# A change to a kernel

A Trainium2 kernel in Tile. Each change is traced through the code before it is run; then its result is given, and at the end why.

## The inputs

From the reference program:

~~~python
D_MODEL = 1024
BATCH = 1
SEQ = 128
DEPTH = 2
DEC_BATCH = 1
DEC_SEQ = 512
PAST_LEN = 128
GRID_W = 64
CHUNK = 16
N_EVEN = (DEPTH + 1) // 2
N_ODD = DEPTH // 2
EPS = 1e-6
H_A = 4
DK_A = 128
DV_A = 128
H_B = 4
DK_B = 64
DV_B = 128
GLA_RANK = 16
GLA_GATE_NORM = 16.0
H_C = 8
DK_C = 128
DV_C = 128
ROPE_BASE = 10000.0
W_A = H_A * DV_A
W_B = H_B * DV_B
W_EVEN = W_A + W_B
W_ODD = H_C * DV_C
EVEN_SPLITS = [H_A * DK_A, W_A, H_A * DK_A, H_A * DK_A, W_A, H_B * DK_B, H_B * DK_B, W_B, W_B, GLA_RANK, GLA_RANK]
EVEN_SPLIT_IDX = np.cumsum(EVEN_SPLITS)[:-1].tolist()
D_IN_EVEN = int(sum(EVEN_SPLITS))
ODD_SPLIT_IDX = [H_C * DK_C, 2 * H_C * DK_C, 2 * H_C * DK_C + W_ODD]
D_IN_ODD = 2 * H_C * DK_C + 2 * W_ODD
kernel_name = "hybrid_hgrn2_gla_retention_diffusion_step"
_drawn_inputs = setup_inputs
def setup_inputs(seed: int = 0) -> dict:
    key = jax.random.key(seed)
    ks = jax.random.split(key, 24)
    f32 = jnp.float32
    nrm = lambda k, shape, s: jax.random.normal(k, shape, f32) * s
    ret_init = jnp.asarray(np.log(2.0 ** (5.0 + np.arange(H_C)) - 1.0), dtype=f32)
    return {
        "x_prompt": nrm(ks[0], (BATCH, SEQ, D_MODEL), 1.0),
        "x_sample": nrm(ks[1], (DEC_BATCH, DEC_SEQ, D_MODEL), 1.0),
        "state_hgrn": nrm(ks[2], (DEC_BATCH, N_EVEN, 2, H_A, DK_A, DV_A), 0.5),
        "state_gla": nrm(ks[3], (DEC_BATCH, N_EVEN, 2, H_B, DK_B, DV_B), 0.5),
        "state_ret": nrm(ks[4], (DEC_BATCH, N_ODD, 2, H_C, DK_C, DV_C), 1.0),
        "c": nrm(ks[5], (DEC_BATCH, D_MODEL), 1.0),
        "c_ctx": nrm(ks[6], (D_MODEL,), 1.0),
        "norm_w": 1.0 + nrm(ks[7], (DEPTH, D_MODEL), 0.02),
        "ada_w": nrm(ks[8], (DEPTH, D_MODEL, 3 * D_MODEL), 0.5 * D_MODEL ** -0.5),
        "ada_b": nrm(ks[9], (DEPTH, 3 * D_MODEL), 0.02),
        "w_in_even": nrm(ks[10], (N_EVEN, D_MODEL, D_IN_EVEN), D_MODEL ** -0.5),
        "hgrn_lb": nrm(ks[11], (N_EVEN + 1, H_A * DK_A), 0.5),
        "gla_gk_w": nrm(ks[12], (N_EVEN, 2, GLA_RANK, H_B * DK_B), GLA_RANK ** -0.5),
        "gla_gk_b": nrm(ks[13], (N_EVEN, 2, H_B * DK_B), 0.02),
        "gn_even": 1.0 + nrm(ks[14], (N_EVEN, W_EVEN), 0.02),
        "w_out_even": nrm(ks[15], (N_EVEN, W_EVEN, D_MODEL), W_EVEN ** -0.5),
        "w_in_odd": nrm(ks[16], (N_ODD, D_MODEL, D_IN_ODD), D_MODEL ** -0.5),
        "ret_decay": ret_init[None, None, :] + nrm(ks[17], (N_ODD, 2, H_C), 0.1),
        "gn_odd": 1.0 + nrm(ks[18], (N_ODD, W_ODD), 0.02),
        "w_out_odd": nrm(ks[19], (N_ODD, W_ODD, D_MODEL), W_ODD ** -0.5),
        "final_norm_w": 1.0 + nrm(ks[20], (D_MODEL,), 0.02),
    }
def setup_inputs(seed=0):
    import zlib
    import numpy as np
    out = dict(_drawn_inputs(seed))
    spreads = {}
    factors = {'state_hgrn': 8.0,
     'state_gla': 8.0,
     'gla_gk_b': 6.083,
     'gn_even': 8.0,
     'gn_odd': 8.0,
     'final_norm_w': 2.94}
    for name, (base, spread) in spreads.items():
        noise = np.random.default_rng([zlib.crc32(name.encode()), seed]).standard_normal(out[name].shape)
        drawn = base * np.exp(spread * noise) if base else spread * noise
        out[name] = __import__('jax').numpy.asarray(drawn.astype(out[name].dtype))
    for name, factor in factors.items():
        out[name] = (out[name] * factor).astype(out[name].dtype)
    return out
~~~

## The kernel

This version passes the check below.

~~~python
from collections import deque
from contextlib import ExitStack
import concourse.bass as bass
import concourse.tile as tile
from concourse import mybir
from concourse._compat import with_exitstack
F32 = mybir.dt.float32
F32R = mybir.dt.float32r
U8 = mybir.dt.uint8
I32 = mybir.dt.int32
AF = mybir.ActivationFunctionType
ALU = mybir.AluOpType
PSUM = bass.MemoryType.PSUM
D = 1024
T = 640
KC = 8
NT = 5
GROUPS = ((0, 256), (256, 384))
EPS = 1e-6
LEVELS = (1, 2, 4, 8, 16, 32, 64)
TILE_ORDER = (2, 3, 4, 0, 1)
C_AQ, C_AI, C_AFF, C_AFB, C_AG = 0, 512, 1024, 1536, 2048
C_BQ, C_BK, C_BV, C_BG, C_BL = 2560, 2816, 3072, 3584, 4096
O_Q, O_K, O_V, O_G = 0, 1024, 2048, 3072
FWD_TILES, BWD_TILES = (0, 1, 2, 3), (0, 2, 3, 4)
LOOK = 4
def group_of(t):
    return (0, t * 128) if t < 2 else (1, (t - 2) * 128)
def ap(view, off, dims):
    return bass.AP(tensor=view.tensor, offset=view.offset + off, ap=[list(view.ap[0])] + [list(d) for d in dims])
@with_exitstack
def hybrid_kernel(
    ctx: ExitStack,
    tc: tile.TileContext,
    x_prompt, x_sample, state_hgrn, state_gla, state_ret, c, c_ctx, norm_w, ada_w, ada_b,
    w_in_even, hgrn_lb, gla_gk_w, gla_gk_b, gn_even, w_out_even, w_in_odd, ret_decay, gn_odd,
    w_out_odd, final_norm_w, k_first, k_mask, k_rope, k_lag, k_ramp,
    y_prompt, y_sample, new_hgrn, new_gla, new_ret,
):
    nc = tc.nc
    V, S, G, PE, SP = nc.vector, nc.scalar, nc.gpsimd, nc.tensor, nc.sync
    MUL, ADD, SUB = ALU.mult, ALU.add, ALU.subtract
    const = ctx.enter_context(tc.tile_pool(name="const", bufs=1))
    hp = ctx.enter_context(tc.tile_pool(name="hp", bufs=1))
    wp = ctx.enter_context(tc.tile_pool(name="wp", bufs=9))
    tok = ctx.enter_context(tc.tile_pool(name="tok", bufs=12))
    misc = ctx.enter_context(tc.tile_pool(name="misc", bufs=2))
    psp = ctx.enter_context(tc.tile_pool(name="psp", bufs=8, space=PSUM))
    dram = ctx.enter_context(tc.tile_pool(name="dram", bufs=1, space=bass.MemoryType.DRAM))
    ctx.enter_context(tc.manual_schedule(engines={mybir.EngineType.PE}))
    def ps(name="ps"):
        return psp.tile([128, 512], F32, tag="ps", name=name)
    def tokt(name):
        return tok.tile([128, D], F32, tag="tok", name=name)
    def t25(name):
        return misc.tile([128, T], F32, tag="t25", name=name, bufs=3)
    x_rows = [x_prompt[0]] + [x_sample[0, 128 * i:128 * i + 128, :] for i in range(4)]
    y_rows = [y_prompt[0]] + [y_sample[0, 128 * i:128 * i + 128, :] for i in range(4)]
    bg, low_bg, clock, deferred = [], [], [0.0], deque()
    def mm(out, lhsT, rhs, share=1, **kw):
        n = 1
        for _, cnt in rhs.ap[1:]:
            n *= cnt
        clock[0] += (max(n, 256) / 2400.0 if lhsT.dtype == F32R else max(n, 128) / 600.0) / share
        PE.matmul(out, lhsT, rhs, **kw)
    def transpose(out, in_):
        clock[0] += 0.109
        PE.transpose(out, in_, ident[0:in_.shape[0], 0:in_.shape[0]])
    def add_bg(gen, delay=0.0, queue=bg):
        queue.append([gen, clock[0] + delay])
    def step(queue):
        e, late = queue[0], len(deferred) if queue is bg else 0
        try:
            e[1] = clock[0] + (next(e[0]) or 0.0)
        except StopIteration:
            queue.pop(0)
            return
        flush(late)
    def flush(n):
        for _ in range(n):
            deferred.popleft()()
    def run(gen):
        for _ in gen:
            while bg and bg[0][1] <= clock[0]:
                step(bg)
            if low_bg and low_bg[0][1] <= clock[0]:
                step(low_bg)
    def drain(left=0, queue=bg):
        while len(queue) > left:
            if queue is bg and low_bg and queue[0][1] > clock[0]:
                step(low_bg)
            clock[0] = max(clock[0], queue[0][1]) if queue is low_bg or not low_bg else clock[0] + 0.3
            if queue[0][1] <= clock[0]:
                step(queue)
        if not left and queue is bg:
            flush(len(deferred))
    cf = const.tile([128, 130], F32, name="cf")
    x_t = [tokt(f"x{t}") for t in range(NT)]
    SP.dma_start(x_t[0], x_rows[0])
    SP.dma_start(cf, k_first)
    ident, sel = cf[:, 0:128], cf[:, 128:130]
    condr = const.tile([16, 128], F32, name="condr")
    nc.scalar.dma_start(condr[0:8, :], c_ctx.rearrange("(k p) -> k p", p=128))
    nc.scalar.dma_start(condr[8:16, :], c.rearrange("o (k p) -> (o k) p", p=128))
    NV = 76
    O_NW, O_LB, O_GKB, O_AB = (0, 8), 16, 24, (28, 52)
    vrows = const.tile([NV, 128], F32, name="vrows")
    ACTQ = nc.scalar
    ACTQ.dma_start(vrows[0:16, :], norm_w.rearrange("l (k p) -> (l k) p", p=128))
    ACTQ.dma_start(vrows[16:24, :], hgrn_lb.rearrange("l (k p) -> (l k) p", p=128))
    ACTQ.dma_start(vrows[24:28, :], gla_gk_b.rearrange("o d (k p) -> (o d k) p", p=128))
    ACTQ.dma_start(vrows[28:76, :], ada_b.rearrange("l (k p) -> (l k) p", p=128))
    mask = const.tile([128, 7, 128], U8, name="mask")
    mhalf = const.tile([128, 1], F32, name="mhalf")
    V.memset(mhalf, -0.5)
    tiny = const.tile([128, 1], F32, name="tiny")
    V.memset(tiny, 1e-38)
    vecs = const.tile([128, NV], F32, name="vecs")
    condp = const.tile([128, KC, 32], F32, name="condp")
    V.memset(condp, 0.0)
    ab = [const.tile([128, 3, KC, 2], F32, name=f"ab{l}") for l in range(2)]
    def rinv(ssum, n, count):
        v = misc.tile([128, 8], F32, tag="rv", name="rv", bufs=3)
        G.tensor_scalar(v[:, :n], ssum, 1.0 / count, EPS, op0=MUL, op1=ADD)
        r = misc.tile([128, 8], F32, tag="rr", name="rr", bufs=3)
        G.tensor_tensor(r[:, :n], v[:, :n], mhalf.to_broadcast([128, n]), op=ALU.pow)
        return r
    specs, loaded, made = [], {}, [0]
    def spec(src):
        specs.append(src)
        return len(specs) - 1
    def raw_load(src):
        raw = wp.tile([128, 512], F32, tag="raw", name="raw", bufs=4)
        r3 = raw.rearrange("p (a b) -> p a b", a=src.shape[1])
        SP.dma_start(r3, src)
        return raw, r3
    def weights(i, look=None):
        while made[0] <= min(i + (LOOK if look is None else look), len(specs) - 1):
            n = made[0]
            src = specs[n]
            raw, _ = raw_load(src)
            wh = wp.tile([128, 512], F32R, tag="wh", name="wh", bufs=8)
            S.copy(wh, raw)
            wl = wp.tile([128, 512], F32R, tag="wl", name="wl", bufs=8)
            G.tensor_tensor(wl, raw, wh.bitcast(F32), op=SUB)
            loaded[n] = tuple(w.rearrange("p (a b) -> p a b", a=src.shape[1]) for w in (wh, wl))
            made[0] += 1
        return loaded[i]
    def fm_spec(w, c0):
        w3 = w.rearrange("(k p) n -> p k n", p=128)
        return [spec(w3[:, 4 * j:4 * j + 4, c0:c0 + 128]) for j in range(2)]
    def tm_spec(w, c0):
        w3 = w.rearrange("(k p) n -> p k n", p=128)
        return [spec(w3[:, j:j + 1, c0:c0 + 512]) for j in range(KC)]
    def group_split(name, g):
        n = GROUPS[g][1]
        return tuple(hp.tile([128, KC, n], F32R, tag=f"{p}{g}", name=f"{name}{p}{g}") for p in "hl")
    def three(out, wh, wl, hh, hl, first, last, swap=False):
        for n, (a, b) in enumerate(((wh, hh), (wh, hl), (wl, hh))):
            if swap:
                a, b = b, a
            mm(out, a, b, start=first and n == 0, stop=last and n == 2)
    def proj_fm(ids, act, use):
        for g in (1, 0):
            n = GROUPS[g][1]
            p = ps("pf")
            hh, hl = act[g]
            for k in range(KC):
                wh, wl = weights(ids[k // 4])
                three(p[:, :n], wh[:, k % 4, :], wl[:, k % 4, :], hh[:, k, :], hl[:, k, :], k == 0, k == KC - 1)
                if k % 2 and k < 7:
                    yield
            use(g, p)
            yield
    def proj_tm(ids, act, use, order=TILE_ORDER):
        for t in order:
            g, o = group_of(t)
            hh, hl = act[g]
            p = ps("pt")
            for k in range(KC):
                wh, wl = weights(ids[k])
                three(p, wh[:, 0, :], wl[:, 0, :], hh[:, k, o:o + 128], hl[:, k, o:o + 128],
                      k == 0, k == KC - 1, swap=True)
                if k % 2 and k < 7:
                    yield
            use(t, p)
            yield
    def ada_load(l, col, pool, **kw):
        w3 = ada_w[l].rearrange("(k p) n -> p k n", p=128)
        for h in range(2):
            t = pool.tile([128, 4, 128], F32, name="araw", **kw)
            SP.dma_start(t, w3[:, 4 * h:4 * h + 4, col:col + 128])
            yield h, t
    def ada_mm(p, n, h, w):
        for kk in range(4):
            mm(p[32 * kk:32 * kk + 32, 128 * n:128 * n + 128], condp[:, 4 * h + kk, :], w[:, kk, :],
               share=4, start=h == 0, stop=h == 1)
    def ada_finish(l, p, parts, k0, nk=None):
        nk = nk or 4 // len(parts)
        nc_ = nk * len(parts)
        row = misc.tile([128, 512], F32, tag="arow", name="arow", bufs=1)
        S.copy(row[:, 0:128 * nc_], p[:, 0:128 * nc_])
        yield 1.0
        q = ps("padv")
        for n in range(nc_):
            mm(q[:, 2 * n:2 * n + 2], row[:, 128 * n:128 * n + 128], sel, start=True, stop=True)
        qv = q[:, 0:2 * nc_].rearrange("p (s k c) -> p s k c", s=len(parts), k=nk)
        bias = vecs[:, O_AB[l]:O_AB[l] + 24].rearrange("p (s k) -> p s k", s=3)
        for i, part in enumerate(parts):
            dst = ab[l][:, part, k0:k0 + nk, :]
            V.tensor_tensor(dst, qv[:, i], bias[:, part, k0:k0 + nk].unsqueeze(2).to_broadcast([128, nk, 2]), op=ADD)
            if part == 1:
                V.tensor_scalar(dst, dst, 1.0, None, op0=ADD)
                nw = vecs[:, O_NW[l] + k0:O_NW[l] + k0 + nk]
                V.tensor_tensor(dst, dst, nw.unsqueeze(2).to_broadcast([128, nk, 2]), op=MUL)
    def ada_stream(l, groups):
        def halves():
            for parts, k0 in groups:
                nk = 4 // len(parts)
                for n in range(4):
                    col = 1024 * parts[n // nk] + 128 * (k0 + n % nk)
                    for h, w in ada_load(l, col, wp, tag="araw", bufs=3):
                        yield n, h, w
        src = halves()
        queue = deque([next(src), next(src)])
        for parts, k0 in groups:
            p = ps("pada")
            for _ in range(8):
                nxt = next(src, None)
                if nxt:
                    queue.append(nxt)
                yield 2.0
                ada_mm(p, *queue.popleft())
            yield from ada_finish(l, p, parts, k0)
            if parts == (2,) and k0:
                yield 1.0
                gate_out(l)
    gate_tiles, gate_dram = {}, {}
    def gate_out(l):
        p = ps("pgate")
        transpose(p[0:16, 0:128], ab[l][:, 2].rearrange("p k c -> p (k c)"))
        rows16 = misc.tile([16, 128], F32, tag="grow", name="grow", bufs=1)
        V.tensor_copy(rows16, p[0:16, 0:128])
        gate_dram[l] = dram.tile([16, 128], F32, name=f"gate{l}")
        ACTQ.dma_start(gate_dram[l], rows16)
    def gate_rows(l):
        gates = gate_tiles[l] = [tokt(f"gate{l}{cc}") for cc in range(2)]
        g = gate_dram[l]
        for cc in range(2):
            ACTQ.dma_start(gates[cc].rearrange("p (k n) -> p k n", k=KC),
                           bass.AP(tensor=g.tensor, offset=g.offset + 128 * cc, ap=[[0, 128], [256, KC], [1, 128]]))
    gated = set()
    def finish_head(l, o, y, gn, col):
        ss = misc.tile([128, 8], F32, tag="ss", name="ss", bufs=3)
        for j, (p, i, _) in enumerate(o):
            junk = misc.tile([128, 128], F32, tag="junk", name="junk", bufs=1)
            S.activation(junk, p[:, 128 * i:128 * i + 128], AF.Square, accum_out=ss[:, j:j + 1])
        r = rinv(ss[:, :len(o)], len(o), 128)
        def finish():
            for j, (p, i, t) in enumerate(o):
                have = (l, col, t) in gated
                gated.add((l, col, t))
                dst = y[t][:, col:col + 128]
                V.scalar_tensor_tensor(dst, p[:, 128 * i:128 * i + 128], r[:, j:j + 1],
                                       dst if have else gn[:, col:col + 128], op0=MUL, op1=MUL)
        deferred.append(finish)
    def gate_use(l, y, gn, c0):
        def use(t, p):
            sg = misc.tile([128, 512], F32, tag="sg", name="sg")
            S.activation(sg, p, AF.Silu)
            have = [(l, c0 + 128 * n, t) in gated for n in range(4)]
            gated.update((l, c0 + 128 * n, t) for n in range(4))
            for a in range(4):
                if a and have[a] == have[a - 1]:
                    continue
                b = a
                while b < 4 and have[b] == have[a]:
                    b += 1
                dst = y[t][:, c0 + 128 * a:c0 + 128 * b]
                V.tensor_tensor(dst, dst if have[a] else gn[:, c0 + 128 * a:c0 + 128 * b],
                                sg[:, 128 * a:128 * b], op=MUL)
        return use
    def y_transposed(y, act, g):
        off, n = GROUPS[g]
        hh, hl = act[g]
        for k in range(KC):
            p = ps("pyt")
            for i in range(n // 128):
                transpose(p[:, 128 * i:128 * i + 128], y[off // 128 + i][:, 128 * k:128 * k + 128])
            S.copy(hh[:, k, :], p[:, :n])
            V.tensor_tensor(hl[:, k, :], p[:, :n], hh[:, k, :].bitcast(F32), op=SUB)
            yield 0.3
    def rms(x, out):
        ss = misc.tile([128, 8], F32, tag="ss", name="ssx", bufs=3)
        S.activation(out, x, AF.Square, accum_out=ss[:, 0:1])
        return rinv(ss[:, 0:1], 1, D)
    def normed(x, out, junk=None):
        V.tensor_scalar(out, x, rms(x, out if junk is None else junk)[:, 0:1], None, op0=MUL)
    def modulate(l, xn, act, g):
        off, n = GROUPS[g]
        hh, hl = act[g]
        for k in range(KC):
            p = ps("pxt")
            for i in range(n // 128):
                transpose(p[:, 128 * i:128 * i + 128], xn[off // 128 + i][:, 128 * k:128 * k + 128])
            f = t25("hf")
            for a, b, cc in (((0, 128, 0), (128, 256, 1)) if g == 0 else ((0, n, 1),)):
                S.activation(f[:, a:b], p[:, a:b], AF.Identity, scale=ab[l][:, 1, k, cc:cc + 1],
                             bias=ab[l][:, 0, k, cc:cc + 1])
            V.tensor_copy(hh[:, k, :], f[:, :n])
            V.tensor_tensor(hl[:, k, :], f[:, :n], hh[:, k, :].bitcast(F32), op=SUB)
            yield 0.3
    def out_use(l, half, xres, after):
        def use(t, p):
            sl = slice(512 * half, 512 * half + 512)
            tmp = misc.tile([128, 512], F32, tag="sg", name="go")
            V.tensor_tensor(tmp, p, gate_tiles[l][0 if t == 0 else 1][:, sl], op=MUL)
            V.tensor_tensor(xres[t][:, sl], xres[t][:, sl], tmp, op=ADD)
            if half:
                after(t)
        return use
    def states(kv, s, decay, st, out):
        for n in range(3):
            V.scalar_tensor_tensor(s[:, 0, n + 1, :], s[:, 0, n, :], decay(0, n + 1),
                                   kv[0][:, 128 * (n + 1):128 * (n + 2)], op0=MUL, op1=ADD)
            m = 3 - n
            V.scalar_tensor_tensor(s[:, 1, m - 1, :], s[:, 1, m, :], decay(1, m + 1),
                                   kv[1][:, 128 * m:128 * (m + 1)], op0=MUL, op1=ADD)
        for d in range(2):
            S.copy(st[:, d, :], kv[d][:, 0:128])
        ACTQ.dma_start(out, st)
    def kv_products(heads, kt, vcol):
        kv = [ps("pkv") for _ in range(2)]
        for d, tiles in enumerate((FWD_TILES, BWD_TILES)):
            for i, t in enumerate(tiles):
                for (a, b), vc in zip(heads, vcol):
                    mm(kv[d][a:b, 128 * i:128 * i + 128], kt[:, d, i, a:b], v_t[t][:, vc:vc + 128],
                              start=True, stop=True)
        return kv
    def outputs(l, heads, am, vcol, ycol, qd, s, y, gn):
        for g in (1, 0):
            off, n = GROUPS[g]
            os_ = [[(p, i, off // 128 + i) for i in range(n // 128)] for p in [ps("po") for _ in heads]]
            for i in range(n // 128):
                t, cols = off // 128 + i, slice(128 * i, 128 * i + 128)
                for o, A, vc in zip(os_, am, vcol):
                    mm(o[i][0][:, cols], A[:, t, :], v_t[t][:, vc:vc + 128], start=True, stop=t == 0)
                for d in range(2 if t else 0):
                    for o, (a, b) in zip(os_, heads):
                        mm(o[i][0][:, cols], qd(a, b, d, t), s[a:b, d, t - 1, :], share=len(heads),
                           start=False, stop=d == 1)
            for o, yc in zip(os_, ycol):
                finish_head(l, o, y, gn, yc)
            yield 0.5
    w0, w1 = w_in_even[0], w_in_odd[0]
    ids_bv = tm_spec(w0, C_BV)
    ids_b = [(fm_spec(w0, C_BQ + 128 * r), fm_spec(w0, C_BK + 128 * r)) for r in range(2)]
    ids_ai = tm_spec(w0, C_AI)
    ids_h = [[fm_spec(w0, cc + 128 * h) for cc in (C_AQ, C_AFF, C_AFB)] for h in range(4)]
    ids_bg = tm_spec(w0, C_BG)
    ids_ag = tm_spec(w0, C_AG)
    ids_o0 = [tm_spec(w_out_even[0], 512 * half) for half in range(2)]
    ids_v = [tm_spec(w1, O_V + 512 * half) for half in range(2)]
    ids_qk = [(fm_spec(w1, O_Q + 128 * h), fm_spec(w1, O_K + 128 * h)) for h in range(8)]
    ids_g = [tm_spec(w1, O_G + 512 * half) for half in range(2)]
    ids_o1 = [tm_spec(w_out_odd[0], 512 * half) for half in range(2)]
    def ada_first(k):
        chunks = []
        for part in range(2):
            t = tokt("ada").rearrange("p (k n) -> p k n", k=KC)
            col = 1024 * part + 128 * k
            SP.dma_start(t, ada_w[0].rearrange("(k p) n -> p k n", p=128)[:, :, col:col + 128])
            chunks.append(t)
        return chunks
    def ada_first_mm(k, chunks):
        p = ps("pada")
        for n, t in enumerate(chunks):
            for h in range(2):
                ada_mm(p, n, h, t[:, 4 * h:4 * h + 4, :])
        return ada_finish(0, p, (0, 1), k, 1)
    first = ExitStack()
    front = first.enter_context(tc.tile_pool(name="front", bufs=1))
    xnt = [front.tile([128, 4, T], F32, name=f"xnt{half}") for half in range(2)]
    junk = front.tile([128, D], F32, name="junk")
    act = [group_split("h0", g) for g in range(2)]
    def first_h(k, g):
        off, n = GROUPS[g]
        f = xnt[k // 4][:, k % 4, off:off + n]
        for a, b, cc in ((0, 128, 0), (128, 256, 1)) if g == 0 else ((0, n, 1),):
            V.tensor_scalar(f[:, a:b], f[:, a:b], ab[0][:, 1, k, cc:cc + 1], ab[0][:, 0, k, cc:cc + 1],
                            op0=MUL, op1=ADD)
        hh, hl = act[g]
        S.copy(hh[:, k, :], f)
        V.tensor_tensor(hl[:, k, :], f, hh[:, k, :].bitcast(F32), op=SUB)
    def x_square(t):
        return rms(x_t[t], junk)
    def x_scaled(t, r):
        V.tensor_scalar(x_t[t], x_t[t], r[:, 0:1], None, op0=MUL)
    def x_turned(t):
        for half in range(2):
            p = ps("pxt")
            for i in range(4):
                transpose(p[:, 128 * i:128 * i + 128], x_t[t][:, 512 * half + 128 * i:512 * half + 128 * i + 128])
            (S.copy if half else V.tensor_copy)(xnt[half][:, :, 128 * t:128 * t + 128],
                                                p.rearrange("p (k n) -> p k n", k=4))
    SP.dma_start(x_t[1], x_rows[1])
    chunks = {0: ada_first(0)}
    for t in range(2, NT):
        SP.dma_start(x_t[t], x_rows[t])
    weights(ids_bv[0], 0)
    chunks[1] = ada_first(1)
    weights(ids_bv[1], 0)
    chunks[2] = ada_first(2)
    with tc.manual_schedule(engines={mybir.EngineType.Activation, mybir.EngineType.DVE, mybir.EngineType.Pool}):
        p = ps("pv")
        transpose(p[:, 0:16], condr)
        S.activation(condp[:, :, 0:2], p[:, 0:16].rearrange("p (c k) -> p k c", c=2), AF.Silu)
        transpose(p[:, 128:128 + NV], vrows)
        V.tensor_copy(vecs, p[:, 128:128 + NV])
        r = [x_square(t) for t in range(2)]
        fin = ada_first_mm(0, chunks[0])
        next(fin)
        for t in range(NT):
            x_scaled(t, r[t])
            if t == 1:
                for _ in fin:
                    pass
            x_turned(t)
            r += [x_square(i) for i in ((2,), (3, 4), (), (), ())[t]]
        first_h(0, 0)
        first_h(0, 1)
        fin = ada_first_mm(1, chunks[1])
        next(fin)
    pv = [ps(f"pbv{t}") for t in range(NT)]
    for k in range(KC):
        wh, wl = weights(ids_bv[k], 1 if k < 6 else LOOK)
        if k + 3 < KC:
            chunks[k + 3] = ada_first(k + 3)
        for t in range(NT):
            g, o = group_of(t)
            three(pv[t], wh[:, 0, :], wl[:, 0, :], act[g][0][:, k, o:o + 128], act[g][1][:, k, o:o + 128],
                  k == 0, k == KC - 1, swap=True)
            if k + 1 < KC and t == 0:
                for _ in fin:
                    pass
                first_h(k + 1, 0)
                first_h(k + 1, 1)
            if k + 2 < KC and t == 1:
                fin = ada_first_mm(k + 2, chunks[k + 2])
                next(fin)
    first.close()
    rows_e = ExitStack()
    rows = rows_e.enter_context(tc.tile_pool(name="rows_e", bufs=1))
    lbv = const.tile([128, 4], F32, name="lbv")
    clb = const.tile([128, 4], F32, name="clb")
    nclb = const.tile([128, 4], F32, name="nclb")
    V.tensor_tensor(lbv, vecs[:, O_LB:O_LB + 4], vecs[:, O_LB + 4:O_LB + 8], op=SUB)
    S.activation(clb, lbv, AF.Sigmoid, scale=-1.0)
    S.activation(lbv, lbv, AF.Sigmoid)
    V.tensor_scalar(nclb, clb, -1.0, None, op0=MUL)
    v_t = [tokt(f"v{t}") for t in range(NT)]
    for t in range(NT):
        V.tensor_copy(v_t[t][:, 512:1024], pv[t])
    mask32 = tokt("mask32").bitcast(I32)[:, 0:896]
    ACTQ.dma_start(mask32, k_mask)
    V.tensor_copy(mask, mask32.rearrange("p (h t) -> p h t", h=7))
    gkw = tokt("gkw")[:, 0:512].rearrange("p (d n) -> p d n", d=2)
    G.memset(gkw, 0.0)
    for gg in range(4):
        for d in range(2):
            ACTQ.dma_start(gkw[32 * gg + 16 * d:32 * gg + 16 * d + 16, d, :], gla_gk_w[0, d])
    wbl = tokt("wbl")[:, 0:256].rearrange("p (k n) -> p k n", k=KC)
    ACTQ.dma_start(wbl, w0.rearrange("(k p) n -> p k n", p=128)[:, :, C_BL:C_BL + 32])
    add_bg(ada_stream(0, [((2,), 0), ((2,), 4)]), queue=low_bg)
    add_bg(ada_stream(1, [((0, 1), 2 * j) for j in range(4)] + [((2,), 0), ((2,), 4)]), queue=low_bg)
    def log_sigmoid(z, lg, n, name):
        np_ = z.shape[0]
        az, e, u, w2, pl = (misc.tile([np_, 16], F32, tag=f"ls{i}", name="ls" + name, bufs=1)[:, :n] for i in range(5))
        S.activation(az, z, AF.Abs)
        S.activation(e, az, AF.Sigmoid, scale=-1.0)
        S.activation(u, az, AF.Sigmoid)
        V.reciprocal(u, u)
        V.tensor_tensor(e, e, u, op=MUL)
        V.tensor_scalar(u, e, 2.0, None, op0=ADD)
        V.reciprocal(u, u)
        V.tensor_tensor(u, u, e, op=MUL)
        V.tensor_tensor(w2, u, u, op=MUL)
        V.tensor_scalar(pl, w2, 1.0 / 17.0, None, op0=MUL)
        for m in (15, 13, 11, 9, 7, 5, 3):
            V.scalar_tensor_tensor(pl, pl, 1.0 / m, w2, op0=ADD, op1=MUL)
        V.scalar_tensor_tensor(pl, pl, 1.0, u, op0=ADD, op1=MUL)
        V.tensor_scalar(lg, z, 0.0, None, op0=ALU.min)
        V.scalar_tensor_tensor(lg, pl, -2.0, lg, op0=MUL, op1=ADD)
    def exp_neg(x, r):
        S.activation(r, x, AF.Sigmoid, scale=-1.0)
        S.activation(x, x, AF.Sigmoid)
        V.reciprocal(r, r)
        V.tensor_tensor(x, x, r, op=MUL)
    dk = const.tile([128, 32], F32, name="dk")
    pt = dram.tile([8, 128, 257], F32, name="pt")
    def decays():
        lags = tokt("lags")
        zb, z8 = lags[:, 800:816], lags[0:8, 816:818]
        ACTQ.dma_start(zb, ret_decay.rearrange("o d h -> o (d h)").to_broadcast([128, 16]))
        ACTQ.dma_start(z8, ret_decay.rearrange("o d h -> (o h) d"))
        ACTQ.dma_start(lags[:, 0:2], k_ramp)
        ACTQ.dma_start(lags[0:8, 2:773], k_lag)
        lg = misc.tile([128, 16], F32, tag="lg", name="lg", bufs=1)
        log_sigmoid(zb, lg, 16, "b")
        for d in range(2):
            V.tensor_scalar(dk[:, 8 * d:8 * d + 8], lg[:, 8 * d:8 * d + 8], lags[:, d:d + 1], None, op0=MUL)
        V.tensor_scalar(dk[:, 16:32], lg, 128.0, None, op0=MUL)
        rk = misc.tile([128, 32], F32, tag="rk", name="rk", bufs=1)
        exp_neg(dk, rk)
        l8 = misc.tile([8, 2], F32, tag="l8", name="l8", bufs=1)
        log_sigmoid(z8, l8, 2, "r")
        tab, rt = t25("tab")[0:8, 0:257], t25("rt")[0:8, 0:257]
        V.tensor_scalar(tab, lags[0:8, 2:259], l8[:, 0:1], None, op0=MUL)
        V.scalar_tensor_tensor(tab, lags[0:8, 259:516], l8[:, 1:2], tab, op0=MUL, op1=ADD)
        exp_neg(tab, rt)
        V.tensor_tensor(tab, tab, lags[0:8, 516:773], op=ADD)
        ACTQ.dma_start(pt, tab.unsqueeze(1).to_broadcast([8, 128, 257]))
    def prepare(Q, q, g1):
        G.tensor_tensor(Q[:, 0, :], q, g1[:, 0, :], op=MUL)
        G.tensor_tensor(Q[:, 1, :], q, g1[:, 1, :], op=MUL)
    def row(q, g1, K, Q, diag, heads, vcol, ycol, s0, out, y_t, gn):
        kf, qf = (X.rearrange("p a t -> p (a t)") for X in (K, Q))
        s = rows.tile([128, 2, 4, 128], F32, tag="S", name="S")
        for d, n in ((0, 0), (1, 3)):
            ACTQ.dma_start(s[:, d, n, :], s0[d])
        am = [rows.tile([128, NT, 128], F32, tag="A", name="A", bufs=2) for _ in heads]
        g = [g1]
        def scores(kmat, qv):
            xs = [[ps("px") for _ in GROUPS] for _ in heads]
            for t in TILE_ORDER:
                gr, o = group_of(t)
                for (a, b), x in zip(heads, xs):
                    mm(x[gr][:, o:o + 128], kmat[a:b, 128 * t:128 * t + 128], qv(a, b, 128 * t),
                       share=len(heads), start=True, stop=True)
            return [(A[:, off // 128:(off + n) // 128, :], x[gr][:, :n].rearrange("p (t s) -> p t s", s=128))
                    for A, x in zip(am, xs) for gr, (off, n) in reversed(list(enumerate(GROUPS)))]
        def kmix(h):
            km = t25("km")
            S.copy(km.rearrange("p (n b h) -> p n b h", b=2, h=h),
                   ap(kf, 0, ([2 * h, T // (2 * h)], [T + h, 2], [1, h])))
            return km
        def merge(h):
            nb, nn = T // (2 * h), T // h
            th = g[0].rearrange("p d n -> p (d n)")
            keys = ap(kf, 0, ([T + h, 2], [2 * h, nb], [1, h]))
            V.tensor_tensor(keys, keys, ap(th, 1, ([nn - 1, 2], [2, nb], [0, h])), op=MUL)
            queries = ap(qf, h, ([T - h, 2], [2 * h, nb], [1, h]))
            V.tensor_tensor(queries, queries, ap(th, 0, ([nn + 1, 2], [2, nb], [0, h])), op=MUL)
            t2 = rows.tile([128, 2, nb], F32, tag=f"T{2 * h}", name=f"T{2 * h}")
            V.tensor_tensor(t2, ap(th, 0, ([nn, 2], [2, nb])), ap(th, 1, ([nn, 2], [2, nb])), op=MUL)
            g[0] = t2
        km = kmix(1)
        kmat, dscale = diag
        for A, x in scores(kmat, lambda a, b, o: q[a:b, o:o + 128]):
            S.activation(A, x, AF.Copy, scale=dscale)
        for n, h in enumerate(LEVELS):
            xs = scores(km, lambda a, b, o: ap(qf[a:b], T + o, ([2 * h, 64 // h], [h - T, 2], [1, h])))
            merge(h)
            if h < 64:
                km = kmix(2 * h)
            for A, x in xs:
                V.copy_predicated(A, mask[:, n, :].unsqueeze(1).to_broadcast(list(A.shape)), x)
            yield D_LEVEL
        kt = tokt("kt").rearrange("p (d t n) -> p d t n", d=2, t=4)
        for d, tiles in enumerate((FWD_TILES, BWD_TILES)):
            p = ps("pkt")
            for i, t in enumerate(tiles):
                transpose(p[:, 128 * i:128 * i + 128], K[:, d, 128 * t:128 * t + 128])
            S.copy(kt[:, d], p.rearrange("p (t n) -> p t n", t=4))
        yield D_KT
        kv = kv_products(heads, kt, vcol)
        st = rows.tile([128, 2, 128], F32, tag="st", name="st")
        t128 = g[0]
        states(kv, s, lambda d, t: t128[:, d, t:t + 1], st, out)
        yield D_KV
        yield from outputs(0, heads, am, vcol, ycol, lambda a, b, d, t: Q[a:b, d, 128 * t:128 * t + 128], s, y_t, gn)
    def new_KQ():
        return tuple(rows.tile([128, 2, T], F32, tag=n, name=n, bufs=2) for n in "KQ")
    def new_q():
        return rows.tile([128, T], F32, tag="q", name="q", bufs=2)
    def new_g():
        return rows.tile([128, 2, T], F32, tag="T1", name="T1", bufs=2)
    gla = []
    for r in range(2):
        (K, Q), q = new_KQ(), new_q()
        def use_bq(g, p, q=q):
            off, n = GROUPS[g]
            S.activation(q[:, off:off + n], p[:, :n], AF.Copy, scale=0.125)
        def use_bk(g, p, K=K):
            off, n = GROUPS[g]
            V.tensor_copy(K[:, 0, off:off + n], p[:, :n])
            S.copy(K[:, 1, off:off + n], p[:, :n])
        run(proj_fm(ids_b[r][0], act, use_bq))
        run(proj_fm(ids_b[r][1], act, use_bk))
        gla.append((K, Q, q, new_g()))
    low = t25("low")
    for g, (off, n) in enumerate(GROUPS):
        p = ps("plow")
        for k in range(KC):
            gg = k % 4
            for part in range(2):
                mm(p[32 * gg:32 * gg + 32, :n], wbl[:, k, :], act[g][part][:, k, :].bitcast(F32), share=4,
                   start=k < 4 and part == 0, stop=k >= 4 and part == 1)
        S.copy(low[:, off:off + n], p[:, :n])
    def gla_gates(r):
        K, Q, q, g1 = gla[r]
        e = Q
        for d in range(2):
            b = vecs[:, O_GKB + 2 * d + r:O_GKB + 2 * d + r + 1]
            for g, (off, n) in enumerate(GROUPS):
                p = ps("pz")
                mm(p[:, :n], gkw[:, d, 128 * r:128 * r + 128], low[:, off:off + n], start=True, stop=True)
                S.activation(e[:, d, off:off + n], p[:, :n], AF.Abs, bias=b)
                V.tensor_scalar(g1[:, d, off:off + n], p[:, :n], b, 0.0, op0=ADD, op1=ALU.min)
        S.activation(e, e, AF.Exp, scale=-1.0)
        S.activation(e, e, AF.Ln, bias=1.0)
        V.tensor_tensor(g1, g1, e, op=SUB)
        y0 = [t25("y0") for d in range(2)]
        for d in range(2):
            S.activation(y0[d], g1[:, d, :], AF.Exp, scale=1.0 / 16.0)
        for d in range(2):
            S.activation(e[:, d, :], y0[d], AF.Ln, bias=tiny)
        V.scalar_tensor_tensor(e, g1, 1.0 / 16.0, e, op0=MUL, op1=SUB)
        for d in range(2):
            V.scalar_tensor_tensor(g1[:, d, :], e[:, d, :], 1.0, y0[d], op0=ADD, op1=MUL)
        prepare(Q, q, g1)
    gla_gates(0)
    gla_gates(1)
    y_t = [tokt(f"y{t}") for t in range(NT)]
    gn = tokt("gn")
    ACTQ.dma_start(gn, gn_even[0:1, :].to_broadcast([128, D]))
    for r in range(2):
        K, Q, q, g1 = gla[r]
        s0 = [state_gla[0, 0, d, 2 * r:2 * r + 2].rearrange("h k v -> (h k) v") for d in range(2)]
        cols = [512 + 256 * r, 640 + 256 * r]
        add_bg(row(q, g1, K, Q, (K[:, 0, :], 2.0), [(0, 64), (64, 128)], cols, cols, s0,
                   new_gla[0, 0, :, 2 * r:2 * r + 2].rearrange("d h k v -> (h k) d v"), y_t, gn), D_GLA + 8.0 * r)
    def v_use(t, p):
        S.copy(v_t[t][:, 0:512], p)
    run(proj_tm(ids_ai, act, v_use))
    for h in range(4):
        q = new_q()
        def use_aq(g, p, q=q):
            off, n = GROUPS[g]
            S.activation(q[:, off:off + n], p[:, :n], AF.Silu)
        run(proj_fm(ids_h[h][0], act, use_aq))
        drain(1)
        g1 = new_g()
        def use_af(d, g1=g1):
            def use(g, p):
                off, n = GROUPS[g]
                S.activation(g1[:, d, off:off + n], p[:, :n], AF.Sigmoid)
            return use
        run(proj_fm(ids_h[h][1], act, use_af(0)))
        run(proj_fm(ids_h[h][2], act, use_af(1)))
        K, Q = new_KQ()
        V.tensor_scalar(K, g1,
                        nclb[:, h:h + 1], clb[:, h:h + 1], op0=MUL, op1=ADD)
        V.tensor_scalar(g1, g1, clb[:, h:h + 1], lbv[:, h:h + 1], op0=MUL, op1=ADD)
        ks = t25("ks")
        G.tensor_tensor(ks, K[:, 0, :], K[:, 1, :], op=ADD)
        prepare(Q, q, g1)
        add_bg(row(q, g1, K, Q, (ks, 1.0), [(0, 128)], [128 * h], [128 * h], [state_hgrn[0, 0, d, h] for d in range(2)],
                   new_hgrn[0, 0, :, h].rearrange("d k v -> k d v"), y_t, gn), D_PREP)
    run(proj_tm(ids_bg, act, gate_use(0, y_t, gn, 512)))
    run(proj_tm(ids_ag, act, gate_use(0, y_t, gn, 0)))
    drain()
    xres = [tokt(f"xr{t}") for t in range(NT)]
    for t in TILE_ORDER:
        SP.dma_start(xres[t], x_rows[t])
    yact = [None, group_split("y0", 1)]
    for _ in y_transposed(y_t, yact, 1):
        pass
    gate_rows(0)
    rows_e.close()
    decays()
    x1 = dram.tile([NT, 128, D], F32, name="x1")
    xn1 = {}
    def after0(t):
        SP.dma_start(x1[t], xres[t])
        xn1[t] = tokt("xn")
        normed(xres[t], xn1[t])
    def out_and_next(l, ids, y, yact, xres, after, nxt):
        yact[0] = group_split(f"y{l}", 0)
        add_bg(y_transposed(y, yact, 0))
        run(proj_tm(ids[0], yact, out_use(l, 0, xres, after), order=(2, 3, 4)))
        drain()
        run(proj_tm(ids[0], yact, out_use(l, 0, xres, after), order=(0, 1)))
        run(proj_tm(ids[1], yact, out_use(l, 1, xres, after), order=(2, 3, 4, 0)))
        if nxt:
            nxt()
        run(proj_tm(ids[1], yact, out_use(l, 1, xres, after), order=(1,)))
        drain()
    act1 = [None, None]
    def next1():
        act1[1] = group_split("h1", 1)
        add_bg(modulate(1, xn1, act1, 1), 1.0)
    out_and_next(0, ids_o0, y_t, yact, xres, after0, next1)
    drain(queue=low_bg)
    rows = ctx.enter_context(tc.tile_pool(name="rows_o", bufs=1))
    cs = rows.tile([128, 2, 512], F32, name="cs")
    ACTQ.dma_start(cs, k_rope.rearrange("p (c t) -> p c t", c=2))
    cos, sin = cs[:, 0, :], cs[:, 1, :]
    dm3 = rows.tile([128, 8, 128], F32, name="dm3")
    ACTQ.dma_start(dm3, bass.AP(tensor=pt.tensor, offset=pt.offset + 128, ap=[[256, 128], [128 * 257, 8], [1, 128]]))
    qdec = [rows.tile([128, 8, 128], F32, name=f"qdec{d}") for d in range(2)]
    for d, off in enumerate((129, 0)):
        ACTQ.dma_start(qdec[d], bass.AP(tensor=pt.tensor, offset=pt.offset + off, ap=[[0, 128], [128 * 257, 8], [1, 128]]))
    gn1 = tokt("gn1")
    ACTQ.dma_start(gn1, gn_odd[0:1, :].to_broadcast([128, D]))
    v1_t = [tokt(f"v1{t}") for t in range(NT)]
    y1 = [tokt(f"y1{t}") for t in range(NT)]
    v_t[:] = v1_t
    def v1_use(half):
        def use(t, p):
            S.copy(v1_t[t][:, 512 * half:512 * half + 512], p)
        return use
    run(proj_tm(ids_v[0], act1, v1_use(0), order=(2,)))
    act1[0] = group_split("h1", 0)
    add_bg(modulate(1, xn1, act1, 0), 1.0)
    run(proj_tm(ids_v[0], act1, v1_use(0), order=(3, 4)))
    drain()
    run(proj_tm(ids_v[0], act1, v1_use(0), order=(0, 1)))
    run(proj_tm(ids_v[1], act1, v1_use(1)))
    def rope(h, qk):
        rot = rows.tile([128, 2, 512], F32, tag="rot", name="rot", bufs=1)
        for b in range(4):
            ACTQ.dma_start(rot[32 * b:32 * b + 32], qk[32 * (b ^ 1):32 * (b ^ 1) + 32, :, 128:T])
        lat = qk[:, :, 128:T]
        V.tensor_tensor(lat, lat, cos.unsqueeze(1).to_broadcast([128, 2, 512]), op=MUL)
        V.tensor_tensor(rot, rot, sin.unsqueeze(1).to_broadcast([128, 2, 512]), op=MUL)
        V.tensor_tensor(lat, lat, rot, op=ADD)
        qd = rows.tile([128, 2, 4, 128], F32, tag="qd", name="qd", bufs=2)
        for d in range(2):
            V.tensor_tensor(qd[:, d], qk[:, 0, 128:T].rearrange("p (t n) -> p t n", t=4),
                            qdec[d][:, h, :].unsqueeze(1).to_broadcast([128, 4, 128]), op=MUL)
        return qd
    def ret_row(h, qk, qd):
        s = rows.tile([128, 2, 4, 128], F32, tag="S", name="S")
        for d, n in ((0, 0), (1, 3)):
            ACTQ.dma_start(s[:, d, n, :], state_ret[0, 0, d, h])
        A = rows.tile([128, NT, 128], F32, tag="A", name="A", bufs=2)
        kt = tokt("kt").rearrange("p (d t n) -> p d t n", d=2, t=4)
        for g in (1, 0):
            off, n = GROUPS[g]
            p, pk = ps("px"), ps("pkt")
            for i in range(n // 128):
                t = off // 128 + i
                mm(p[:, 128 * i:128 * i + 128], qk[:, 1, 128 * t:128 * t + 128], qk[:, 0, 128 * t:128 * t + 128],
                   start=True, stop=True)
            for i in range(n // 128):
                t = off // 128 + i
                transpose(pk[:, 128 * i:128 * i + 128], qk[:, 1, 128 * t:128 * t + 128])
            V.tensor_tensor(A[:, off // 128:(off + n) // 128, :], p[:, :n].rearrange("p (t s) -> p t s", s=128),
                            dm3[:, h, :].unsqueeze(1).to_broadcast([128, n // 128, 128]), op=MUL)
            p3 = pk[:, :n].rearrange("p (t s) -> p t s", s=128)
            for d, (dst, src) in enumerate((((2, 4), (0, 2)), ((1, 4), (0, 3))) if g else (((0, 2), (0, 2)), ((0, 1), (0, 1)))):
                S.activation(kt[:, d, dst[0]:dst[1], :], p3[:, src[0]:src[1], :], AF.Copy,
                             scale=dk[:, 8 * d + h:8 * d + h + 1])
        yield D_KT
        kv = kv_products([(0, 128)], kt, [128 * h])
        st = rows.tile([128, 2, 128], F32, tag="st", name="st")
        states(kv, s, lambda d, t: dk[:, 16 + 8 * d + h:17 + 8 * d + h], st, new_ret[0, 0, :, h].rearrange("d k v -> k d v"))
        yield D_KV
        yield from outputs(1, [(0, 128)], [A], [128 * h], [128 * h], lambda a, b, d, t: qd[:, d, t - 1, :], s, y1, gn1)
    for h in range(8):
        drain(1)
        qk = rows.tile([128, 2, T], F32, tag="qk", name="qk", bufs=3)
        def use_q1(g, p, qk=qk):
            off, n = GROUPS[g]
            S.copy(qk[:, 0, off:off + n], p[:, :n])
        def use_k1(g, p, qk=qk):
            off, n = GROUPS[g]
            S.activation(qk[:, 1, off:off + n], p[:, :n], AF.Copy, scale=128.0 ** -0.5)
        run(proj_fm(ids_qk[h][0], act1, use_q1))
        run(proj_fm(ids_qk[h][1], act1, use_k1))
        add_bg(ret_row(h, qk, rope(h, qk)), D_ROPE)
    run(proj_tm(ids_g[0], act1, gate_use(1, y1, gn1, 0)))
    run(proj_tm(ids_g[1], act1, gate_use(1, y1, gn1, 512)))
    drain()
    xres1 = [tokt(f"xr1{t}") for t in range(NT)]
    for t in TILE_ORDER:
        SP.dma_start(xres1[t], x1[t])
    yact1 = [None, group_split("y1", 1)]
    for _ in y_transposed(y1, yact1, 1):
        pass
    gate_rows(1)
    fw = tokt("fw")
    ACTQ.dma_start(fw, final_norm_w.unsqueeze(0).to_broadcast([128, D]))
    def after1(t):
        yo = tokt("yo")
        r = rms(xres1[t], yo)
        V.scalar_tensor_tensor(yo, xres1[t], r[:, 0:1], fw, op0=MUL, op1=MUL)
        SP.dma_start(y_rows[t], yo)
    out_and_next(1, ids_o1, y1, yact1, xres1, after1, None)
D_LEVEL, D_KT, D_KV, D_GLA, D_PREP, D_ROPE = 3.2, 2.0, 2.0, 16.0, 6.0, 9.0
_INS = ['x_prompt', 'x_sample', 'state_hgrn', 'state_gla', 'state_ret', 'c', 'c_ctx', 'norm_w', 'ada_w', 'ada_b',
        'w_in_even', 'hgrn_lb', 'gla_gk_w', 'gla_gk_b', 'gn_even', 'w_out_even', 'w_in_odd', 'ret_decay', 'gn_odd',
        'w_out_odd', 'final_norm_w']
_OUTS = [(1, 128, 1024), (1, 512, 1024), (1, 1, 2, 4, 128, 128), (1, 1, 2, 4, 64, 128), (1, 1, 2, 8, 128, 128)]
def _constants():
    import numpy as np
    i = np.arange(128)
    first = np.zeros((128, 130), np.float32)
    first[:, 0:128] = np.eye(128)
    for g in range(4):
        for cc in range(2):
            first[32 * g + cc, 128 + cc] = 1.0
    mask = np.stack([((i[:, None] // (2 * h)) == (i[None, :] // (2 * h))) & ((i[:, None] // h) != (i[None, :] // h))
                     for h in LEVELS], 1).astype(np.int32).reshape(128, 7 * 128)
    t = np.arange(512)
    inv = (np.float32(10000.0) ** (-np.arange(0, 64, 2, dtype=np.float32) / np.float32(64))).astype(np.float32)
    pos = np.where(i[:, None] < 64, t[None, :] // 64, t[None, :] % 64).astype(np.float32)
    ang = (pos * inv[i % 32][:, None]).astype(np.float32).astype(np.float64)
    rope = np.concatenate([np.cos(ang), np.sin(ang) * np.where(i % 64 < 32, -1.0, 1.0)[:, None]], 1).astype(np.float32)
    j = np.arange(-128, 129)
    lag = np.tile(np.concatenate([np.maximum(j, 0), np.maximum(-j, 0), j == 0]).astype(np.float32), (8, 1))
    ramp = np.stack([127 - i, i], 1).astype(np.float32)
    return [("k_first", first), ("k_mask", mask), ("k_rope", rope), ("k_lag", lag), ("k_ramp", ramp)]
def kernel(**inputs):
    import numpy as np
    import concourse.bacc as bacc
    from concourse.bass_utils import run_bass_kernel_spmd
    nc = bacc.Bacc("TRN2", target_bir_lowering=False, num_devices=1)
    arrays, args = {}, []
    for name, a in [(n, inputs[n]) for n in _INS] + _constants():
        a = np.ascontiguousarray(a)
        arrays[f"in_{name}_dram"] = a
        args.append(nc.dram_tensor(f"in_{name}_dram", a.shape, mybir.dt.from_np(a.dtype), kind="ExternalInput").ap())
    for i, shape in enumerate(_OUTS):
        args.append(nc.dram_tensor(f"out_{i}_dram", shape, F32, kind="ExternalOutput").ap())
    with tile.TileContext(nc) as tc:
        hybrid_kernel(tc, *args)
    r = run_bass_kernel_spmd(nc, [arrays], core_ids=[0])
    return tuple(r.results[0][f"out_{i}_dram"] for i in range(len(_OUTS)))
~~~

## The check

Each version is built for the chip and then run in the instruction-level simulator with its race detector on. The run must end, and the outputs must be finite and agree with the reference within bounds. A version can fail by a data race, a semaphore race, a deadlock, NaN or inf, wrong values, a read of memory that it has not written, or a refusal by the build. The simulator fills memory that was never written with NaN and refuses most reads of bytes that still belong to an earlier tile. Tile gives a tile its slot at its first write; tiles of one tag take their slots in the order in which the code first writes them, while other ready work may be reordered; a deadlock over slots is found when the kernel is built.

## Change 1, to the kernel above

~~~diff
--- before.py
+++ after.py
@@ -113,6 +113,8 @@
     mask = const.tile([128, 7, 128], U8, name="mask")
     mhalf = const.tile([128, 1], F32, name="mhalf")
     V.memset(mhalf, -0.5)
+    eps = const.tile([128, 1], F32, name="eps")
+    V.memset(eps, EPS)
     tiny = const.tile([128, 1], F32, name="tiny")
     V.memset(tiny, 1e-38)
     vecs = const.tile([128, NV], F32, name="vecs")
@@ -310,15 +312,11 @@
             V.tensor_copy(hh[:, k, :], f[:, :n])
             V.tensor_tensor(hl[:, k, :], f[:, :n], hh[:, k, :].bitcast(F32), op=SUB)
             yield 0.3
-    def out_use(l, half, xres, after):
-        def use(t, p):
-            sl = slice(512 * half, 512 * half + 512)
-            tmp = misc.tile([128, 512], F32, tag="sg", name="go")
-            V.tensor_tensor(tmp, p, gate_tiles[l][0 if t == 0 else 1][:, sl], op=MUL)
-            V.tensor_tensor(xres[t][:, sl], xres[t][:, sl], tmp, op=ADD)
-            if half:
-                after(t)
-        return use
+    def add_out(l, t, p, x, cols, n):
+        tmp = misc.tile([128, 512], F32, tag="sg", name="go")[:, :n]
+        V.tensor_tensor(tmp, p[:, :n], gate_tiles[l][0 if t == 0 else 1][:, cols], op=MUL)
+        V.tensor_tensor(x[:, cols], x[:, cols], tmp, op=ADD)
+        return tmp
     def states(kv, s, decay, st, out):
         for n in range(3):
             V.scalar_tensor_tensor(s[:, 0, n + 1, :], s[:, 0, n, :], decay(0, n + 1),
@@ -685,22 +683,27 @@
         SP.dma_start(x1[t], xres[t])
         xn1[t] = tokt("xn")
         normed(xres[t], xn1[t])
-    def out_and_next(l, ids, y, yact, xres, after, nxt):
+    def out_start(l, ids, y, yact, use):
         yact[0] = group_split(f"y{l}", 0)
         add_bg(y_transposed(y, yact, 0))
-        run(proj_tm(ids[0], yact, out_use(l, 0, xres, after), order=(2, 3, 4)))
+        run(proj_tm(ids[0], yact, use, order=(2, 3, 4)))
         drain()
-        run(proj_tm(ids[0], yact, out_use(l, 0, xres, after), order=(0, 1)))
-        run(proj_tm(ids[1], yact, out_use(l, 1, xres, after), order=(2, 3, 4, 0)))
-        if nxt:
-            nxt()
-        run(proj_tm(ids[1], yact, out_use(l, 1, xres, after), order=(1,)))
-        drain()
+        run(proj_tm(ids[0], yact, use, order=(0, 1)))
     act1 = [None, None]
     def next1():
         act1[1] = group_split("h1", 1)
         add_bg(modulate(1, xn1, act1, 1), 1.0)
-    out_and_next(0, ids_o0, y_t, yact, xres, after0, next1)
+    def out0(half):
+        def use(t, p):
+            add_out(0, t, p, xres[t], slice(512 * half, 512 * half + 512), 512)
+            if half:
+                after0(t)
+        return use
+    out_start(0, ids_o0, y_t, yact, out0(0))
+    run(proj_tm(ids_o0[1], yact, out0(1), order=(2, 3, 4, 0)))
+    next1()
+    run(proj_tm(ids_o0[1], yact, out0(1), order=(1,)))
+    drain()
     drain(queue=low_bg)
     rows = ctx.enter_context(tc.tile_pool(name="rows_o", bufs=1))
     cs = rows.tile([128, 2, 512], F32, name="cs")
@@ -792,12 +795,35 @@
     gate_rows(1)
     fw = tokt("fw")
     ACTQ.dma_start(fw, final_norm_w.unsqueeze(0).to_broadcast([128, D]))
-    def after1(t):
-        yo = tokt("yo")
-        r = rms(xres1[t], yo)
-        V.scalar_tensor_tensor(yo, xres1[t], r[:, 0:1], fw, op0=MUL, op1=MUL)
-        SP.dma_start(y_rows[t], yo)
-    out_and_next(1, ids_o1, y1, yact1, xres1, after1, None)
+    sums = {}
+    def out1(t, p, c0, n):
+        x, cols = xres1[t], slice(c0, c0 + n)
+        tmp = add_out(1, t, p, x, cols, n)
+        ss = misc.tile([128, 2], F32, tag="sq", name="sq", bufs=8)
+        S.activation(tmp, x[:, cols], AF.Square, scale=1.0 / 32.0, accum_out=ss[:, 0:1])
+        G.tensor_tensor(ss[:, 1:2], ss[:, 0:1], sums[t][:, 1:2] if t in sums else eps, op=ADD)
+        sums[t] = ss
+        if c0 + n < D:
+            V.tensor_tensor(x[:, cols], x[:, cols], fw[:, cols], op=MUL)
+            return
+        r = misc.tile([128, 8], F32, tag="rr", name="rr", bufs=3)[:, 0:1]
+        G.tensor_tensor(r, ss[:, 1:2], mhalf, op=ALU.pow)
+        S.activation(x[:, 0:c0], x[:, 0:c0], AF.Copy, scale=r)
+        ACTQ.dma_start(y_rows[t][:, 0:c0], x[:, 0:c0])
+        V.scalar_tensor_tensor(x[:, cols], x[:, cols], r, fw[:, cols], op0=MUL, op1=MUL)
+        SP.dma_start(y_rows[t][:, cols], x[:, cols])
+    def out1_half(half):
+        return lambda t, p: out1(t, p, 512 * half, 512)
+    out_start(1, ids_o1, y1, yact1, out1_half(0))
+    run(proj_tm(ids_o1[1], yact1, out1_half(1), order=(2, 3, 4, 0)))
+    for part in range(2):
+        p = ps("pt")
+        for k in range(KC):
+            wh, wl = weights(ids_o1[1][k])
+            cols = slice(256 * part, 256 * part + 256)
+            three(p[:, 0:256], wh[:, 0, cols], wl[:, 0, cols], yact1[0][0][:, k, 128:256], yact1[0][1][:, k, 128:256],
+                  k == 0, k == KC - 1, swap=True)
+        out1(1, p, 512 + 256 * part, 256)
 D_LEVEL, D_KT, D_KV, D_GLA, D_PREP, D_ROPE = 3.2, 2.0, 2.0, 16.0, 6.0, 9.0
 _INS = ['x_prompt', 'x_sample', 'state_hgrn', 'state_gla', 'state_ret', 'c', 'c_ctx', 'norm_w', 'ada_w', 'ada_b',
         'w_in_even', 'hgrn_lb', 'gla_gk_w', 'gla_gk_b', 'gn_even', 'w_out_even', 'w_in_odd', 'ret_decay', 'gn_odd',
~~~

### Trace

1. Hunks in order.
 - Hunk 1: adds const tile `eps` [128,1] and a Vector memset.
 - Hunk 2: replaces `out_use` with `add_out` (tag "sg", width n, returns `tmp`).
 - Hunk 3: `out_and_next` becomes `out_start` plus inline layer-0 code with `out0`; its tail `drain()` stays for layer 0 and goes for layer 1.
 - Hunk 4: `after1` and tile `yo` go. `out1` adds tag "sq" [128,2] bufs=8, a "rr" tile, in-place work on `xres1`, and split output DMAs. The last token tile is computed in two 256-column PSUM tiles.

2. `eps`: `V.memset(eps, EPS)` is issued in the prologue before any reader. `EPS` is the module's 1e-6 and lower-case `eps` shadows nothing. Its only reader is the Pool `tensor_tensor` in `out1`, as a [128,1] fp32 SBUF operand of the same shape as `ss[:, 0:1]`. Closed by the memset.

3. Space, since the odd phase is tight; bytes per partition, small tiles padded to 32.
 - tok 12×4096 = 49152.
 - wp: raw 8192 + wh 16384 + wl 16384 + araw 6144 = 47104.
 - hp: 16384 + 24576 = 40960.
 - const: cf 544, condr 512, vrows 512, mask 896, mhalf and tiny 64, vecs 320, condp 1024, ab 384, the three lb tiles 96, dk 128 = 4480, and 32 for `eps` = 4512.
 - misc: t25 7680, rv/rr/ss 288, arow 2048, grow 512, junk 512, sg 4096, ls 320, lg/rk/l8 224 = 15680, and 8×32 = 256 for "sq" = 15936.
 - Subtotal 157664.
 - `rows_o`: cs 4096, dm3 4096, qdec 8192, rot 4096, qd 8192, S 4096, A 5120, st 1024, qk 15360 = 54272.
 - Total 211936.
 
 The Trainium skill's SBUF page gives 224 − 16 ≈ 208 KiB usable, which is 212992. About 1056 bytes remain. `rows_e` is 51200, so that phase is lower (208864). It fits, with a small residue of doubt over bytes reserved by the builder.

4. Layer 0 order. `out_start(0, ids_o0, y_t, yact, out0(0))` splits y0 group 0, queues the transposes, runs tiles 2,3,4, drains, then runs 0,1. Then come half 1 with 2,3,4,0, `next1()`, tile 1 and `drain()`. This is the old sequence. `out0(1)` calls `after0(t)` after the add, as before. `act1` precedes `next1`. `add_out` with n=512 issues the same multiply and add. No change in effect.

5. Does dropping the tail `drain()` for layer 1 lose work? `low_bg` was emptied by `drain(queue=low_bg)`. `bg` receives only `y_transposed(y1, yact1, 0)`, and the `drain()` inside `out_start` finishes it before tiles 0,1. `deferred` is filled only by `finish_head`, and those were flushed by the `drain()` before `xres1`. Nothing is left behind.

6. First trip of `out1`: t=2, c0=0, n=512. `add_out` writes `tmp` = p·gate and adds it to x[:,0:512]. ScalarE then writes `tmp` = (x/32)² and `accum_out` gives Σx²/1024, since the engine forms func(scale·in). Pool writes `ss[:,1:2]` = that + eps. Because 512 < 1024, Vector multiplies x[:,0:512] by `fw` and returns. That multiply overwrites bytes which Square reads. The dependency is a tracked write-after-read between two engines, so Tile orders it, and the sum uses the unweighted residual.

7. Middle trip: t=2, c0=512. `ss[:,0:1]` is the second half's sum; adding `sums[2][:,1:2]` gives mean + eps exactly once. `r` = that^(-0.5) using `mhalf`. ScalarE scales x[:,0:512], already weighted, by `r`; Vector computes x[:,512:1024]·r·fw. Each half has received fw once and r once, so the values equal the old normalisation up to rounding. The per-partition `scale=r` on `AF.Copy` is a [128,1] SBUF pointer, a form the ScalarE page supports.

8. Last trip: t=1. Half 0 left a sum for columns 0..511. Part 0: c0=512, n=256, end 768 < 1024, so it accumulates and weights 512..767. Part 1: c0=768, end 1024, scales 0..767 by r and finishes 768..1023. Three sums are chained and eps enters once. Output columns 0:768 and 768:1024 are covered once each.

9. Matmul operands of that part loop: `yact1[0]` was set in `out_start` to (hh, hl), with [128,8,256] each. Columns 128:256 are tile 1, as `group_of(1)` gives (0,128). `wh[:, 0, cols]` uses 0:256, then 256:512 of the half-1 weights, giving output columns 512+256·part. Start is at k=0 on the first product and stop at k=7 on the last. Each part takes its own `ps` tile, and the Vector read touches `p[:, :256]`, all written.

10. Are those weights still resident? `ids_o1[1]` holds the last eight specs, and "wh" and "wl" have eight buffers. Nothing is made after them, so `weights` returns the tiles already loaded and no later tile takes their slots.

11. Could "sq" run out? Half 0 takes five tiles (t=2,3,4,0,1), half 1 takes the sixth to eighth for t=2,3,4. The ninth (t=0) needs a freed slot, such as that of t=2's first tile, last read by t=2's half-1 Pool add, which precedes it and depends on nothing later. Tiles ten and eleven likewise take slots that earlier half-1 trips have released. No cycle.

12. The "sg" tiles (two) are now held until Square ends. Could Square sit behind weight copies on ScalarE that wait for PE? At t=2, k=7 of half 0, `weights` has issued `S.copy` for `ids_o1[1][0..3]`, whose slots free only after tile 1 reads `ids_o1[0]`. If ScalarE held strict code order, Square for t=2 would wait, and Vector would stall at the third `tmp`. But a copy without a slot is not ready, and ScalarE is unpinned here (only PE is manually scheduled), so Square may go first. PE also needs only five PSUM tiles for that half against eight, plus transposes whose ScalarE copies need the same reordering. No cycle forms.

13. `fw` and tok: y1 5, xr1 5, gates 2 fill twelve; `fw` takes a slot freed by y1[2..4], whose transposes were issued before it. Its first read moves earlier, to half 0, yet the DMA waits on nothing later than those transposes. Without `yo`, pressure falls.

14. Output DMAs: the ACT one reads x[:,0:c0] after the ScalarE scale; the SP one reads x[:,c0:] after the Vector write. Issue on a queue does not imply completion, but each waits on its producer by a Tile semaphore. The DRAM regions are disjoint, so no order between them is needed.

15. Pool reads `ss[:,1:2]` straight after writing it. The GPSIMD page warns only about partitions another core wrote; here lanes stay in their own partition, and Tile adds the wait too. No Pool operand is in PSUM.

16. Weighing: no fault was found. The riskiest new access is the in-place fw multiply over columns that Square reads, closed by the tracked order of `S.activation(tmp, x[:, cols], ...)` before `V.tensor_tensor(x[:, cols], ...)`. The remaining doubts are the 1 KiB of SBUF left and the slot schedule. The forecast is a pass.

Verdict before the run: it passes the check (chance of passing: 88 in 100).

### Result

The version passed the check.

## Why change 1 passed

A near version deadlocked:

~~~text
DeadlockException: Deadlock detected!
Tile sq_7962 (needed by I-7963, InstActivation from kernel.py::803) is waiting for a slot of tag 'sq' (without tag= or offset=, a tile's tag is its name) of pool 'misc' (bufs=4); all of that tag's slots are held by sq_7809, sq_7861, sq_7898, sq_7930.
Tile go_8052 (needed by I-8053, InstTensorTensor from kernel.py::317) is waiting for a slot of tag 'sg' of pool 'misc' (bufs=2); all of that tag's slots are held by go_7959, go_8015.
If the tiles on a line above must be live at the same time, raise bufs= for their tag or give some of them another tag.
  line 863, in kernel: with tile.TileContext(nc) as tc:
~~~

From that version to this one:

~~~diff
--- before.py
+++ after.py
@@ -800,5 +800,5 @@
         x, cols = xres1[t], slice(c0, c0 + n)
         tmp = add_out(1, t, p, x, cols, n)
-        ss = misc.tile([128, 2], F32, tag="sq", name="sq", bufs=4)
+        ss = misc.tile([128, 2], F32, tag="sq", name="sq", bufs=8)
         S.activation(tmp, x[:, cols], AF.Square, scale=1.0 / 32.0, accum_out=ss[:, 0:1])
         G.tensor_tensor(ss[:, 1:2], ss[:, 0:1], sums[t][:, 1:2] if t in sums else eps, op=ADD)
~~~

The easiest break was the life of the "sq" tiles. `sums[t] = ss` keeps each half-0 tile until the half-1 add of the same token tile reads `sums[t][:, 1:2]`. Half 0 runs in the order 2, 3, 4, 0, 1, so five tiles are live when t=2 of half 1 asks for a sixth. That sixth tile takes the result of the add that releases the first, so by count at least six slots are needed (six itself not run). `bufs=8` covers this. The ninth tile comes after t=2's half-1 add, which releases a slot.

With `bufs=4`, `sq_7809`, `sq_7861`, `sq_7898` and `sq_7930` are likely t=2, 3, 4 and 0 of half 0, and `sq_7962` is t=1's tile. It waits for a release that only a half-1 add gives, yet that add writes a tile which comes after `sq_7962` in tag order. The "sg" line follows from this: `go_7959`, likely t=1's `tmp`, cannot be released before its Square, which needs `sq_7962`. `go_8015` is then likely held by t=2 of half 1, and `go_8052` starves.

The rule, first writes of one tag in code order, is the check's; the message shows the holders.

On a chip. No chip run of this version is shown, and a pass in the simulator leaves that open.

The trace in hindsight. The forecast was right. Step 11 decided it: five half-0 tiles, then the ninth reusing the slot of t=2's first tile, whose last reader is t=2's half-1 add. Step 16 did not name this as the riskiest access and chose the in-place `fw` multiply; the near version's fault lies in step 11's place. The SBUF sum recounts to 211936 of about 212,800 bytes, about 900 left, and the pass settles that doubt together with the slot doubt of step 12. Step 12 rested partly on a guess about how the scheduler reorders ScalarE's copies, which the pass supports for this build only.

To carry over. When a loop keeps one tile per item for a second pass over the items, count the tiles live when the second pass asks for its first new one. If they share a tag, `bufs` must cover all kept tiles plus that one if it is written before the kept one is released.
